# A change to a kernel

A Trainium2 kernel in raw Bass. Each change is traced through the code before it is run; then its result is given, and at the end why.

## The inputs

From the reference program:

~~~python
D_MODEL = 1024
BATCH = 1
SEQ = 1024
DEPTH = 1
MEM_LEN = 256
EPS = 1e-6
D_MIX = D_MODEL
D_CONV = D_MIX // 2
CONV_HEADS = 8
CONV_WIDTH = 31
D_SSM = D_MIX - D_CONV
SSM_GROUP = 16
N_SSM_GROUPS = D_SSM // SSM_GROUP
SSM_STATE = 64
N_XHEADS = 4
XHEAD_DIM = D_MODEL // N_XHEADS
N_EXPERT_GROUPS = 4
EXPERTS_PER_GROUP = 8
N_EXPERTS = N_EXPERT_GROUPS * EXPERTS_PER_GROUP
TOP_K = 2
D_EXPERT = D_MODEL // 2
MOE_BLOCK = 128
kernel_name = "hymba_conformer_s5_hmoe_block"
~~~

The reference program's inputs, by name, type and shape:

~~~text
x: float32 [1, 1024, 1024]
mem: float32 [1, 256, 1024]
norm_mix_w: float32 [1, 1024]
w_in: float32 [1, 1024, 1536]
conv_w: float32 [1, 31, 512]
conv_b: float32 [1, 512]
conv_ln_w: float32 [1, 512]
conv_ln_b: float32 [1, 512]
ssm_A_re: float32 [1, 32, 64]
ssm_A_im: float32 [1, 32, 64]
ssm_log_dt: float32 [1, 32]
ssm_B_re: float32 [1, 32, 64, 16]
ssm_B_im: float32 [1, 32, 64, 16]
ssm_C_re: float32 [1, 32, 16, 64]
ssm_C_im: float32 [1, 32, 16, 64]
ssm_D: float32 [1, 32, 16]
ssm_glu_w: float32 [1, 32, 16, 32]
w_out: float32 [1, 1024, 1024]
norm_x_w: float32 [1, 1024]
norm_mem_w: float32 [1, 1024]
xq_w: float32 [1, 1024, 1024]
xk_w: float32 [1, 1024, 1024]
xv_w: float32 [1, 1024, 1024]
xo_w: float32 [1, 1024, 1024]
norm_ffn_w: float32 [1, 1024]
router_group_w: float32 [1, 1024, 4]
router_group_b: float32 [1, 4]
router_expert_w: float32 [1, 1024, 32]
router_expert_b: float32 [1, 4, 8]
moe_w1: float32 [1, 32, 1024, 512]
moe_w3: float32 [1, 32, 1024, 512]
moe_w2: float32 [1, 32, 512, 1024]
final_norm_w: float32 [1024]
~~~

## The kernel

This version passes the check below. Parts that the changes do not touch are left out, as marked.

~~~python
from contextlib import ExitStack
import numpy as np
import concourse.bass as bass
from concourse import mybir
F32 = mybir.dt.float32
F32R = mybir.dt.float32r
I32 = mybir.dt.int32
ALU = mybir.AluOpType
ACT = mybir.ActivationFunctionType
AX = mybir.AxisListType
P = 128
KB = 1024
# ... lines 13 to 22 left out
def hymba_layer(nc, x, mem, norm_mix_w, w_in, conv_w, conv_b, conv_ln_w, conv_ln_b,
# ... lines 24 to 27 left out
    _, S, D = x.shape
    M = mem.shape[1]
    TAPS, DC = conv_w.shape[1:]
    G, NS, CH = B_re.shape[1:]
    NG = router_group_w.shape[2]
    NE = router_expert_w.shape[2]
    EPG = NE // NG
    F = moe_w1.shape[3]
    EPS = 1e-6
    NT = S // P
    KD = D // P
    KC = DC // P
# ... lines 40 to 42 left out
    HD = D // NH
# ... lines 44 to 46 left out
    Q4 = KC
    GQ = P // CH
    PQ = GQ // 2
# ... lines 50 to 56 stand in the diff
    xn_rows = nc.dram_tensor("xn_rows", (S, D), F32, kind="Internal").ap()
    y_rows = nc.dram_tensor("y_rows", (2 * S, D), F32, kind="Internal").ap()
    base = (nc.sbuf_base + 63) // 64 * 64
    def sb(name, kb, shape, dt=F32):
        return nc.alloc_sbuf_tensor_at(name, shape, dt, offset=base + int(kb * KB))
    slab = [sb(f"slab{i}", 16 * i, [P, KD, BANK]) for i in range(3)]
    h = sb("h", 48, [P, NT, D])
# ... lines 64 to 70 left out
    mem_rows = sb("mem_rows", 68, [P, MT, D])
    xT = sb("xT", 80, [P, KD, S])
# ... lines 73 to 76 left out
    conv_acc = yT[:, KC:KD, :]
    c_raw = sb("c_raw", 112, [CH, 2, G * NS])
    PAD = TAPS - 1
    conv_in = sb("conv_in", 128, [P, KC, S + PAD])
    squares = sb("squares", 128, [P, 2, KC, BANK])
    u_perm = sb("u_perm", 144.5, [P, Q4, T, NC])
    b_raw = sb("b_raw", 144.5, [P, 2, NP, CH])
    rows_raw = sb("rows_raw", 146.5, [P, P])
# ... lines 85 to 91 stand in the diff
    phase = [sb("phase0", 172.5, [P, 2, PQ, NC]), sb("phase1", 44, [P, 2, PQ, NC])]
    bpow = sb("bpow", 176.5, [P, 2, PQ, P])
    kern = sb("kern", 180.5, [P, GQ, CH])
# ... lines 95 to 100 left out
    at = [195.25]
    def small(name, shape, dt=F32):
        n = int(np.prod(shape[1:])) * 4
        t = sb(name, at[0], shape, dt)
        at[0] += (n + 31) // 32 * 32 / KB
        assert base + at[0] * KB <= nc.sbuf_usable_end, (name, at[0])
# ... lines 107 to 109 left out
    par = small("par", [P, 5 * KD + 4 * KC])
# ... lines 111 to 117 left out
    stat = small("stat", [P, 3, NT])
# ... lines 119 to 132 left out
    xs = [sb("xs0", 40, [P, D]), sb("xs1", 88, [P, D])]
# ... lines 134 to 146 left out
    at[0] = 160.5
    def late(name, shape, dt=F32):
        n = int(np.prod(shape[1:])) * 4
        t = sb(name, at[0], shape, dt)
        at[0] += (n + 31) // 32 * 32 / KB
        assert at[0] <= 195.25, name
# ... lines 153 to 155 left out
    iota_n = late("iota_n", [P, P])
    assign_no = late("assign_no", [P, 2, NT])
# ... lines 158 to 166 left out
    rank = late("rank", [P, NT, NE])
    over = late("over", [P, NE, 7])
# ... lines 169 to 180 stand in the diff
    meta = late("meta", [P, MAXOV + 1], I32)
    gidx = [late(f"gidx{i}", [P, 1], I32) for i in range(2)]
    sidx = [late(f"sidx{i}", [P, 1], I32) for i in range(2)]
    fin_w = sb("fin_w", 203.25, [P, D])
    NRAW, NSPLIT = 6, 4
    HALF = KD // 2
    raw = [sb(f"raw{i}", 8 * i, [P, HALF, F]) for i in range(NRAW)]
    SPLIT_AT = (128, 144, 96, 112)
    w_hi = [sb(f"w_hi{i}", at_kb, [P, HALF, F], F32R) for i, at_kb in enumerate(SPLIT_AT)]
    w_lo = [sb(f"w_lo{i}", at_kb + 8, [P, HALF, F], F32R) for i, at_kb in enumerate(SPLIT_AT)]
    xg = [sb(f"xg{i}", 80 + 4 * i, [P, D]) for i in range(2)]
# ... lines 192 to 196 left out
    hid_hi = sb("hid_hi", 180, [P, KF, P], F32R)
    hid_lo = sb("hid_lo", 182, [P, KF, P], F32R)
# ... lines 199 to 206 stand in the diff
    bank_full = [sem(f"bank_full{i}") for i in range(8)]
    bank_free = [sem(f"bank_free{i}") for i in range(8)]
    bank_uses = [0] * 8
    use_of = {}
    consts_ready = sem("consts_ready")
    pool_step = sem("pool_step")
# ... lines 213 to 218 stand in the diff
    x_in = [sem(f"x_in{t}") for t in range(NT)]
    mem_in = sem("mem_in")
# ... lines 221 to 267 left out
    xn_out = [sem("xn_out0"), sem("xn_out1")]
# ... lines 269 to 273 left out
    sel_ready = sem("sel_ready")
    sel_used = sem("sel_used")
    class Norm:
        def __init__(self, name, *more):
            self.squares, self.var, self.root, self.rstd = (
                sem(f"{name}_{x}") for x in ("squares", "var", "root", "rstd"))
            if "scaled" in more:
                self.scaled = sem(f"{name}_scaled")
            if "stored" in more:
                self.stored = sem(f"{name}_stored")
    nx, nf = (Norm(n, "scaled", "stored") for n in ("nx", "nf"))
    nm, n1 = (Norm(n, "scaled") for n in ("nm", "n1"))
    n2 = Norm("n2")
    raw_in = [sem(f"raw_in{i}") for i in range(6)]
    hi_ready = sem("hi_ready")
    lo_ready = sem("lo_ready")
    piece_used = sem("piece_used")
    xg_in = [sem("xg_in0"), sem("xg_in1")]
    y_sent = [sem("y_sent0"), sem("y_sent1")]
    gidx_ready = sem("gidx_ready")
    sidx_ready = sem("sidx_ready")
    xg_turned = sem("xg_turned")
# ... lines 296 to 306 left out
    xg_clear = sem("xg_clear")
    rows_moved = sem("rows_moved")
    y_in = [sem(f"y_in{i}") for i in range(NY)]
    comb = sem("comb")
    out_ready = sem("out_ready")
    out_stored = [sem("out_stored0"), sem("out_stored1")]
    def full(eng, key):
        b, n = use_of[key]
        eng.wait_ge(bank_full[b], n)
        return bank[b]
    def wait_for(eng, s, n):
        if not (isinstance(n, int) and n <= 0):
            eng.wait_ge(s, n)
    def linker(eng, step):
        count = [0]
        def link(ins):
            count[0] += 1
            ins.then_inc(step, 1)
            eng.wait_ge(step, count[0])
# ... lines 326 to 328 left out
    slabs = [(w_in[0], 0, 0, None), (w_in[0], BANK, 1, None), (w_in[0], 2 * BANK, 2, None),
             (xk_w[0], 0, 0, ("g", KC - 1, 1)), (xk_w[0], BANK, 1, ("g", KC - 1, 1)),
# ... lines 331 to 340 left out
    with nc.Block() as block:
        @block.tensor
        def _(pe):
            def take(*banks):
                for b in banks:
                    if bank_uses[b]:
                        pe.wait_ge(bank_free[b], bank_uses[b])
            def give(b, ins, key):
                bank_uses[b] += 1
                use_of[key] = (b, bank_uses[b])
                ins.then_inc(bank_full[b], 1)
# ... lines 352 to 358 stand in the diff
                pe.wait_ge(norm.scaled, t + 1)
                take(*banks)
                for c in range(KD):
                    last = turn(bank[banks[c // 4]][:, (c % 4) * P:(c % 4 + 1) * P], src[:, c * P:(c + 1) * P])
                    if c == 3:
                        give(banks[0], last, (key, t, 0))
                bank_uses[banks[1]] += 1
# ... lines 366 to 372 stand in the diff
            give(2, last, "a_raw")
            pe.wait_ge(late_params_in, 16 * 3)
            for ri in range(2):
                for p in range(NP):
# ... lines 377 to 387 stand in the diff
                            last = nc.tensor.matmul(bank[b][:], slab[w][:, k, i * P:(i + 1) * P],
                                                    xT[:, k, half * BANK:(half + 1) * BANK],
# ... lines 390 to 392 left out
            for i in range(KC):
                for half in range(2):
                    b = 4 + half
                    take(b)
                    for k in range(KD):
                        last = nc.tensor.matmul(bank[b][:], slab[2][:, k, i * P:(i + 1) * P],
                                                xT[:, k, half * BANK:(half + 1) * BANK],
                                                start=(k == 0), stop=(k == KD - 1))
                    give(b, last, ("u", i, half))
            for t in range(MT):
                turn_rows(nm, mem_rows[:, t, :], t, (6, 7), "m")
            def setup(q):
# ... lines 405 to 410 left out
                for g2 in range(2):
                    take(g2)
                    rows = slice(g2 * NS, (g2 + 1) * NS)
# ... lines 414 to 439 left out
            def chunk_outputs(q):
# ... lines 441 to 444 left out
                for p in PAIRS:
# ... lines 446 to 448 left out
                    for ri in range(2):
                        for g2 in range(2):
                            rows = slice(g2 * NS, (g2 + 1) * NS)
# ... lines 452 to 479 left out
            def channel_means(src, ready, key):
                for half in range(2):
                    pe.wait_ge(ready, half + 1 if ready is not conv_done else KC)
# ... lines 483 to 525 left out
            pe.wait_ge(yconv_ready, KC)
# ... lines 527 to 556 left out
            for s in range(NT + 2):
# ... lines 558 to 588 left out
                if 0 <= t:
                    pe.wait_ge(nf.stored, t + 1)
# ... lines 591 to 609 left out
            give(1, nc.tensor.matmul(bank[1][:, 0:NT * NE], ones[:], mask, start=True, stop=True), "total")
            take(2)
            pe.wait_ge(sel_ready, 1)
# ... lines 613 to 615 left out
            last.then_inc(sel_used, 1)
            bank_uses[2] += 1
            take(*range(8))
            def turn_tokens(b, n, i):
                pe.wait_ge(xg_in[b], 16 * n)
# ... lines 621 to 623 left out
                last.then_inc(xg_turned, 1)
            def piece_ready(j, k):
                pe.wait_ge(hi_ready, 12 * j + k + 1)
                pe.wait_ge(lo_ready, 12 * j + k + 1)
                return w_hi[k % NSPLIT], w_lo[k % NSPLIT]
            def up(j, k, b, out, half):
# ... lines 630 to 634 left out
                last.then_inc(piece_used, 1)
# ... lines 636 to 640 left out
            def down(j, k, i):
# ... lines 642 to 644 left out
                for part in range(2):
# ... lines 646 to 653 left out
                    last.then_inc(piece_used, 1)
# ... lines 655 to 666 left out
            def next_block(j, s, final=False):
                i, b, k = 2 * j + 1 + s, 1 - s, 4 + 6 * s
                tokens_ready(i)
                up(j, k, b, bank[2][:], 0)
                turn_hidden(i - 1)
                up(j, k + 1, b, bank[2][:], 1)
                down(j, k + 2, i - 1)
                if not final:
                    turn_tokens(s, j + 2, i + 1)
                up(j, k + 4, b, bank[3][:], 0)
                up(j, k + 5, b, bank[3][:], 1)
# ... lines 678 to 682 left out
            for s in range(2):
                next_block(0, s)
            with pe.Fori(1, NE // 2 - 1) as j:
                for s in range(2):
                    next_block(j, s)
            next_block(NE // 2 - 1, 0, final=True)
            last_down(NE // 2 - 1)
            further = pe.value_load(meta[0:1, MAXOV:MAXOV + 1], min_val=0, max_val=MAXOV)
            with pe.Fori(0, MAXOV // 2) as o:
                with pe.If(2 * o < further):
                    turn_tokens(0, NE // 2 + o + 1, NE + 2 * o)
                    first_block(NE // 2 + o)
                    next_block(NE // 2 + o, 0, final=True)
                    last_down(NE // 2 + o)
        @block.sync
        def _(sp):
            def load_slab(n):
                w, c0, place, after = slabs[n]
                if after:
# ... lines 702 to 713 stand in the diff
            load_slab(3)
            load_slab(4)
# ... lines 716 to 740 left out
            for t in range(NT):
                sp.dma_start(h[:, t, :], x_rows[t]).then_inc(x_in[t], 16)
# ... lines 743 to 753 left out
            def load_half(j, k, weights, e, half):
                for part in (hi_ready, lo_ready):
                    wait_for(sp, part, 12 * j + k - NRAW + 1)
                n = HALF * F
                sp.dma_start(raw[k % NRAW][:].rearrange("p c f -> p (c f)"),
                             weights[bass.ds(e, 1)].rearrange("o (p c) f -> p (o c f)", p=P)
                             [:, half * n:(half + 1) * n]).then_inc(raw_in[k % NRAW], 16)
            def load_first(j, e):
                for k, (w, half) in enumerate(((w1, 0), (w1, 1), (w3, 0), (w3, 1))):
                    load_half(j, k, w, e, half)
            def load_next(j, s, e, before):
                for k, (w, n, half) in enumerate(((w1, e, 0), (w1, e, 1), (w2, before, 0), (w2, before, 1),
# ... lines 766 to 770 left out
            for half in range(2):
                full(sp, ("h2", NT - 1, half))
            load_first(0, 0)
            full(sp, ("h2T", NT - 2, 1))
            sp.wait_ge(xn_out[0], 16 * NT // 2)
            for s in range(2):
                load_next(0, s, 1 + s, s)
            with sp.Fori(1, NE // 2 - 1) as j:
                for s in range(2):
# ... lines 780 to 787 stand in the diff
                    e0, e1 = (sp.value_load(meta[0:1, bass.ds(2 * o + b, 1)], min_val=0, max_val=NE - 1)
                              for b in range(2))
# ... lines 790 to 792 left out
            sp.dma_start(fin_w[:], final_norm_w.partition_broadcast(P)).then_inc(final_w_in, 16)
# ... lines 794 to 800 left out
        def _(pool):
            link = linker(pool, pool_step)
            link(nc.gpsimd.memset(ident[:], 0.0))
# ... lines 804 to 812 stand in the diff
            for g in range(GQ):
                for e in range(2):
# ... lines 815 to 817 left out
            pool.wait_ge(nx.squares, NT)
            nc.gpsimd.memset(conv_in[:, :, 0:PAD], 0.0).then_inc(v_ready, 1)
            pool.wait_ge(nx.scaled, NT)
# ... lines 821 to 852 left out
            def tables(q):
# ... lines 854 to 878 left out
                for k, w in enumerate((1, 2, 4)):
# ... lines 880 to 887 left out
                for k in range(7):
                    w = 1 << k
                    power_up([e[:, ri, :, w:2 * w] for ri in range(2)], [e[:, ri, :, 0:w] for ri in range(2)],
                             [ph[:, ri, k, ps].unsqueeze(2).to_broadcast([P, PQ, w]) for ri in range(2)],
                             False, (PQ, w), phase_ready if k == 6 else None, q + 1)
            for i in range(KC):
                gated(i, 0)
                gated(i, 1)
                if i == 1:
# ... lines 897 to 905 stand in the diff
            nc.gpsimd.memset(ones[:], 1.0).then_inc(route_consts, 1)
            iota = dict(allow_small_or_imprecise_dtypes=True)
            nc.gpsimd.iota(iota_n[:], pattern=[[1, P]], base=0, channel_multiplier=0, **iota).then_inc(route_consts, 1)
# ... lines 909 to 914 stand in the diff
                    .then_inc(lo_ready, 1)
            last_token = pool.to_reg(S - 1)
            last_row = pool.to_reg(2 * S - 1)
            def fetch(b):
                pool.sem_inc(rows_moved, 1)
                nc.gpsimd.indirect_dma_start(
                    out=xg[b][:], out_offset=None, in_=xn_rows,
                    in_offset=bass.IndirectOffsetOnAxis(ap=gidx[b][:, 0:1], axis=0),
                    bounds_check=last_token, oob_is_err=False).then_inc(xg_in[b], 16)
            def send(b, i):
                pool.wait_ge(sidx_ready, i + 1)
                pool.wait_ge(yb_ready, i + 1)
                pool.sem_inc(rows_moved, 1)
                nc.gpsimd.indirect_dma_start(
# ... lines 929 to 938 stand in the diff
            for i in (2, 3):
# ... lines 940 to 991 stand in the diff
                nc.scalar.activation(scratch, src, ACT.Square, accum_out=st[:, 0, t:t + 1])\
                    .then_inc(norm.squares, 1)
# ... lines 994 to 996 left out
            def act_scale(norm, dst, src, t, st):
                act.wait_ge(norm.rstd, t + 1)
                nc.scalar.activation(dst, src, ACT.Copy, scale=st[:, 2, t:t + 1]).then_inc(norm.scaled, 1)
            act.wait_ge(x_in[0], 16)
            act_squares(nx, h[:, 0, :], 0, junk_x[:], stat)
            for t in range(NT):
                if t + 1 < NT:
                    act.wait_ge(x_in[t + 1], 16)
                    act_squares(nx, h[:, t + 1, :], t + 1, junk_x[:], stat)
                act_root(nx, t, stat)
# ... lines 1007 to 1010 left out
            act.wait_ge(nx.scaled, NT)
# ... lines 1012 to 1015 left out
            for i in range(KC):
                for half in range(2):
# ... lines 1018 to 1021 left out
                    nc.scalar.activation(conv_a[:], src[:], ACT.Copy).then_inc(conv_a_ready, 1)
                    act.wait_ge(conv_a_ready, n + 1)
                    nc.scalar.sem_inc(bank_free[half], 1)
# ... lines 1025 to 1027 left out
                    nc.scalar.sem_inc(bank_free[2 + half], 1)
            for q in range(NQ):
                for half in range(2):
                    src = full(act, ("u", q, half))
                    nc.scalar.activation(u_perm[:, q, :, half * NC // 2:(half + 1) * NC // 2],
                                         src[:].rearrange("p (c j) -> p j c", j=T), ACT.Copy).then_inc(u_ready, 1)
                    act.wait_ge(u_ready, 2 * q + half + 1)
                    nc.scalar.sem_inc(bank_free[4 + half], 1)
            for t in range(MT):
                for c in range(KD):
                    src = full(act, ("m", t, c // 4))
                    nc.scalar.activation(memT[:, c, t * P:(t + 1) * P], src[:, (c % 4) * P:(c % 4 + 1) * P], ACT.Copy,
                                         scale=par[:, 16 + c:17 + c]).then_inc(memT_ready, 1)
                    if c % 4 == 3:
                        act.wait_ge(memT_ready, t * KD + c + 1)
                        nc.scalar.sem_inc(bank_free[6 + c // 4], 1)
            def read_out(key, dst, src, ready, count, **how):
                b, _ = use_of[key]
                full(act, key)
                nc.scalar.activation(dst, src(bank[b]), how.pop("func", ACT.Copy), **how).then_inc(ready, 1)
                act.wait_ge(ready, count)
                nc.scalar.sem_inc(bank_free[b], 1)
# ... lines 1050 to 1115 left out
            def high_part(key, dst, ready, **how):
                src = full(act, key)
                nc.scalar.activation(dst, src[:], ACT.Copy, **how).then_inc(ready, 1)
# ... lines 1119 to 1141 left out
            for s in range(NT + 2):
                if s < NT:
# ... lines 1144 to 1146 left out
                    for hd in range(NH):
# ... lines 1148 to 1150 left out
                        if hd % 2:
                            act.wait_ge(exp_done, NH * s + hd + 1)
                            nc.scalar.sem_inc(bank_free[hd // 2], 1)
                if s + 1 < NT:
                    turned_high("h1T", s + 1, hT_hi, hT_hi_ready)
                if s + 2 < NT:
                    act_scale(n1, x1s[:], h[:, s + 2, :], s + 2, stat)
                t = s - 1
                if 0 <= t < NT:
# ... lines 1160 to 1162 left out
                    act_squares(nf, h[:, t, :], t, junk[:], stat)
                    act_root(nf, t, stat)
                    if t >= 2:
                        full(act, ("h2T", t - 2, 1))
                        act.wait_ge(xn_out[t % 2], 16 * (t // 2))
                    act_scale(nf, xs[t % 2][:], h[:, t, :], t, stat)
                    act.wait_ge(nf.scaled, t + 1)
                    act.dma_start(xn_rows[t * P:(t + 1) * P, :], xs[t % 2][:]).then_inc(xn_out[t % 2], 16)
                t = s - 2
                if 0 <= t:
# ... lines 1173 to 1186 stand in the diff
            def gate_of(j, k):
                act.wait_ge(piece_used, 12 * j + k)
                nc.scalar.activation(gate_act[:], bank[2][:], ACT.Silu).then_inc(gate_ready, 1)
            def hidden_high(i):
                act.wait_ge(hid_turned, i + 1)
                nc.scalar.activation(hid_hi[:].rearrange("p f n -> p (f n)"), bank[4][:], ACT.Copy)\
                    .then_inc(hid_hi_ready, 1)
            def rows_out(j, k, b):
                act.wait_ge(piece_used, 12 * j + k)
                wait_for(act, y_sent[b], 16 * j)
# ... lines 1197 to 1204 stand in the diff
                split_high(j, 5)
                tokens_high(1, 2 * j + 1)
                split_high(j, 6)
                split_high(j, 7)
            def next_block(j, s, final=False):
                i, k = 2 * j + 1 + s, 4 + 6 * s
                hidden_high(i - 1)
                split_high(j, k + 4)
                gate_of(j, k + 2)
                split_high(j, k + 5)
                split_high(j, k + 6)
                rows_out(j, k + 4, s)
                split_high(j, k + 7)
                if not final:
                    tokens_high(s, i + 1)
                    split_high(j, k + 8)
                    split_high(j, k + 9)
# ... lines 1222 to 1229 stand in the diff
            with act.Fori(1, NE // 2 - 1) as j:
                for s in range(2):
                    next_block(j, s)
            next_block(NE // 2 - 1, 0, final=True)
            last_down(NE // 2 - 1)
# ... lines 1235 to 1240 stand in the diff
            act.wait_ge(comb, 1)
            act_squares(n2, h[:, 0, :], 0, junk_f[:], stat)
            for t in range(NT):
                if t + 1 < NT:
                    act.wait_ge(comb, t + 2)
                    act_squares(n2, h[:, t + 1, :], t + 1, junk_f[:], stat)
                act_root(n2, t, stat)
        @block.vector
        def _(dve):
            link = linker(dve, dve_step)
            V = nc.vector
            def ts(out, a, s1, s2, op0, op1=ALU.bypass):
                return V.tensor_scalar(out, a, s1, s2, op0, op1)
            def stt(out, a, s, b, op0, op1):
                return V.scalar_tensor_tensor(out=out, in0=a, scalar=s, in1=b, op0=op0, op1=op1)
            def tt(out, a, b, op):
                return V.tensor_tensor(out, a, b, op)
            def frees(key, ins):
                ins.then_inc(bank_free[use_of[key][0]], 1)
            def dve_var(norm, t, st):
                dve.wait_ge(norm.squares, t + 1)
                ts(st[:, 1, t:t + 1], st[:, 0, t:t + 1], 1.0 / D, EPS, ALU.mult, ALU.add).then_inc(norm.var, 1)
            def dve_rstd(norm, t, st):
                dve.wait_ge(norm.root, t + 1)
                V.reciprocal(st[:, 2, t:t + 1], st[:, 1, t:t + 1]).then_inc(norm.rstd, 1)
            def dve_store(norm, key, dst, t, c0):
                for b in range(2):
                    src = full(dve, (key, t, b))
                    w = par[:, c0 + 4 * b:c0 + 4 * b + 4].unsqueeze(2).to_broadcast([P, 4, P])
# ... lines 1270 to 1290 stand in the diff
            full(dve, "a_raw")
            link(V.tensor_copy(t16[:, 0:3], bank[2][:, 0:3 * NP].rearrange("p (i n) -> p i n", n=NP)))
            V.sem_inc(bank_free[2], 1)
            full(dve, "c_raw")
            c_turned = bank[3][:].rearrange("p (r n h) -> p r n h", r=2, n=NP)
            link(V.tensor_copy(ct[:, 0], c_turned[:, 0]))
            link(ts(ct[:, 1], c_turned[:, 1], -1.0, None, ALU.mult))
            V.sem_inc(bank_free[3], 1)
# ... lines 1299 to 1301 left out
            def expm1_poly(out, f):
                link(ts(out, f, 1.0 / 5040, None, ALU.mult))
                for c in (1.0 / 720, 1.0 / 120, 1.0 / 24, 1.0 / 6, 0.5, 1.0):
                    link(stt(out, out, c, f, ALU.add, ALU.mult))
            link(ts(z(3), ldt, LOG2E, ROUND, ALU.mult, ALU.add))
            link(ts(z(3), z(3), ROUND, None, ALU.subtract))
            link(stt(z(4), z(3), -LN2_HI, ldt, ALU.mult, ALU.add))
# ... lines 1309 to 1324 left out
            ts(z(4), z(4), -PI_LOW, PI_LOW, ALU.max, ALU.min).then_inc(trig_in, 1)
# ... lines 1326 to 1346 left out
            dve.wait_ge(late_params_in, 16 * 3)
# ... lines 1348 to 1370 left out
            V.sem_inc(setup_ready, 1)
# ... lines 1372 to 1384 left out
            def rotate(q):
# ... lines 1386 to 1394 left out
                V.sem_inc(bank_free[6], 1)
                V.sem_inc(bank_free[7], 1)
# ... lines 1397 to 1414 left out
                V.sem_inc(states_ready, 1)
# ... lines 1416 to 1419 left out
            def gated(q):
                for jh in range(2):
# ... lines 1422 to 1428 left out
                    V.sem_inc(bank_free[use_of[("glu", q, jh, 0)][0]], 1)
# ... lines 1430 to 1432 left out
            for half in range(2):
# ... lines 1434 to 1437 left out
                V.sem_inc(bank_free[use_of[("mean", half)][0]], 1)
# ... lines 1439 to 1441 left out
            for half in range(2):
                src = full(dve, ("lnvar", half))
                ts(ln_var[:, half], src[:], EPS, None, ALU.add).then_inc(ln_v, 1)
                dve.wait_ge(ln_v, half + 1)
                V.sem_inc(bank_free[use_of[("lnvar", half)][0]], 1)
# ... lines 1447 to 1459 left out
            def low_part(key, dst, high, ready, made, counts, scale=None):
# ... lines 1461 to 1469 left out
                V.sem_inc(bank_free[use_of[key][0]], 1)
# ... lines 1471 to 1480 left out
            for t in range(NT):
                dve.wait_ge(x_in[t], 32)
                for half in range(2):
# ... lines 1484 to 1487 left out
                    V.sem_inc(bank_free[use_of[("h1", t, half)][0]], 1)
# ... lines 1489 to 1499 left out
            for s in range(NT + 2):
# ... lines 1501 to 1518 left out
                if 0 <= t < NT:
                    for half in range(2):
# ... lines 1521 to 1524 left out
                        V.sem_inc(bank_free[use_of[("h2", t, half)][0]], 1)
# ... lines 1526 to 1564 left out
            total = bank[1][:, 0:NT * NE].rearrange("p (t e) -> p t e", e=NE)
# ... lines 1566 to 1568 left out
            V.sem_inc(bank_free[1], 1)
            full(dve, "rank")
            link(tt(rank[:], bank[0][:, 0:NT * NE].rearrange("p (t e) -> p t e", e=NE), offs[:, 0:NT], ALU.add))
            V.sem_inc(bank_free[0], 1)
            further, upto_e, shift_e, first_e = ev[:, 0], ev[:, 1], ev[:, 2], ev[:, 3]
# ... lines 1574 to 1578 left out
            link(tt(shift_e, shift_e, iota_n[:, 0:NE], ALU.subtract))
            link(ts(shift_e, shift_e, float(NE - 1), float(P), ALU.add, ALU.mult))
            link(ts(first_e, iota_n[:, 0:NE], float(P), None, ALU.mult))
            link(ts(etmp[:], rank[:], float(P), None, ALU.is_ge))
            link(tt(etmp[:], etmp[:], shift_e.unsqueeze(1).to_broadcast([P, NT, NE]), ALU.mult))
            link(tt(rank[:], rank[:], etmp[:], ALU.add))
            link(tt(rank[:], rank[:], first_e.unsqueeze(1).to_broadcast([P, NT, NE]), ALU.add))
            for k in range(2):
                link(tt(etmp[:], rank[:], pick[:, k], ALU.mult))
                link(V.tensor_reduce(out=posf[:, 0, k], in_=etmp[:], axis=AX.X, op=ALU.add))
            link(V.tensor_copy(posi[:, 0], posf[:, 0]))
            link(ts(posi[:, 1], posi[:, 0], 7, None, ALU.logical_shift_right))
            link(ts(posi[:, 0], posi[:, 0], P - 1, None, ALU.bitwise_and))
            link(V.tensor_copy(posf[:], posi[:]))
            def spread(a, n):
                return a.rearrange("p k t -> p (k t)").unsqueeze(2).to_broadcast([P, 2 * NT, n])
            def count(n):
# ... lines 1596 to 1602 stand in the diff
            link(stt(slotv[:, 1], slots, -1.0, slotv[:, 0], ALU.add, ALU.add))
# ... lines 1604 to 1615 stand in the diff
                dve.wait_ge(xg_in[b], 16 * n)
                copy_rows(0, gidx[b], block, gidx_ready)
            def weigh_tokens(i):
                dve.wait_ge(xg_turned, i + 1)
                for half in range(2):
                    w = par[:, 48 + 4 * half:52 + 4 * half].unsqueeze(2).to_broadcast([P, 4, P])
# ... lines 1622 to 1628 left out
            def split_low(j, k):
                dve.wait_ge(hi_ready, 12 * j + k + 1)
                tt(w_lo[k % NSPLIT][:], raw[k % NRAW][:], w_hi[k % NSPLIT][:].bitcast(F32), ALU.subtract)\
                    .then_inc(lo_ready, 1)
            def gate_up(j, k, i):
                dve.wait_ge(gate_ready, i + 1)
                dve.wait_ge(piece_used, 12 * j + k)
# ... lines 1636 to 1656 left out
            def next_block(j, s, gather=False, final=False):
                i, k = 2 * j + 1 + s, 4 + 6 * s
                hidden_low(i - 1)
                split_low(j, k + 4)
                scatter_rows(j, s)
                split_low(j, k + 5)
                split_low(j, k + 6)
                if gather:
                    next_gather(s, j + 2, i + 3)
                if not final:
                    weigh_tokens(i + 1)
                split_low(j, k + 7)
                if not final:
                    tokens_low(s, i + 1)
                    split_low(j, k + 8)
                gate_up(j, k + 6, i)
                if not final:
                    split_low(j, k + 9)
            def last_down(j):
                hidden_low(2 * j + 1)
# ... lines 1677 to 1702 stand in the diff
            def combine(t):
                dve.wait_ge(y_in[t % NY], 16 * (t // NY + 1))
# ... lines 1705 to 1720 stand in the diff
         "ssm_D", "ssm_glu_w", "w_out", "norm_x_w", "norm_mem_w", "xq_w", "xk_w", "xv_w", "xo_w",
         "norm_ffn_w", "router_group_w", "router_group_b", "router_expert_w", "router_expert_b",
# ... lines 1723 to 1735 left out
~~~

## The check

Each version is built for the chip and then run in the instruction-level simulator with its race detector on. The run must end, and the outputs must be finite and agree with the reference within bounds. A version can fail by a data race, a semaphore race, a deadlock, NaN or inf, wrong values, a read of memory that it has not written, or a refusal by the build. The simulator fills memory that was never written with NaN and refuses most reads of bytes that still belong to an earlier tile.

## Change 1, to the kernel above

~~~diff
--- before.py
+++ after.py
@@ -50,7 +50,7 @@
     NP = G // 2
     NR = NG + NE
     MAXOV = 2 * S // P
-    NB = NE + MAXOV
+    NB = NE + MAXOV + 2
     assert CH * T == P and 2 * NS == P and NC == P and S == 2 * BANK and D == 2 * BANK
     u_bounce = nc.dram_tensor("u_bounce", (Q4, GQ, CH, T, NC), F32, kind="Internal").ap()
     y_bounce = nc.dram_tensor("y_bounce", (Q4, GQ, CH, T, NC), F32, kind="Internal").ap()
@@ -85,7 +85,7 @@
     taps_raw = sb("taps_raw", 147, [P, P])
     a_raw = sb("a_raw", 147.5, [NP, 3, P])
     dt_raw = sb("dt_raw", 149, [NP, 2])
-    xs0 = [sb(f"xs0_{i}", 150 + 4 * i, [P, D]) for i in range(2)]
+    xs0 = [sb(f"xs0_{i}", at_kb, [P, D]) for i, at_kb in enumerate((150, 154, 164.5, 168.5))]
     lift = [sb("lift0", 160.5, [P, 2, PQ, P]), sb("lift1", 32, [P, 2, PQ, P])]
     toep = [sb("toep0", 164.5, [P, GQ, P]), sb("toep1", 36, [P, GQ, P])]
     readout = [sb("readout0", 168.5, [P, 2, PQ, P]), sb("readout1", 40, [P, 2, PQ, P])]
@@ -169,12 +169,12 @@
     ev = late("ev", [P, 5, NE])
     posi = late("posi", [P, 2, 2, NT], I32)
     posf = late("posf", [P, 2, 2, NT])
-    row_of = sb("row_of", 88, [P, 2 * NT, P])
-    block_of = sb("block_of", 188, [P, 2 * NT, NB])
+    row_of = sb("row_of", 176, [P, 2 * NT, P], F32R)
+    block_of = sb("block_of", 188, [P, 2 * NT, NB], F32R)
     slotv = late("slotv", [P, 2, NB])
     ovcmp = late("ovcmp", [P, MAXOV, NE])
     ovf = late("ovf", [P, MAXOV + 1])
-    assert at[0] <= 188
+    assert at[0] <= 176
     at[0] = 192
     gates = late("gates", [P, NT, 2])
     rows_of_block = late("rows_of_block", [P, 2, NB], I32)
@@ -199,8 +199,8 @@
     yb = [sb("yb0", 184, [P, D]), sb("yb1", 92, [P, D])]
     NY = 4
     ytile = [sb(f"ytile{i}", 80 + 8 * i, [P, 2, D]) for i in range(NY)]
-    otile = [sb(f"otile{i}", 112 + 4 * i, [P, D]) for i in range(2)]
-    junk_f = sb("junk_f", 120, [P, D])
+    otile = [sb(f"otile{i}", 112 + 4 * i, [P, D]) for i in range(4)]
+    junk_f = sb("junk_f", 128, [P, D])
     bank = [nc.alloc_psum_tensor(f"bank{i}", [P, BANK], F32) for i in range(8)]
     def sem(name):
         return nc.alloc_semaphore(name)
@@ -213,6 +213,7 @@
     dve_step = sem("dve_step")
     act_step = sem("act_step")
     params_in = sem("params_in")
+    poles_in = sem("poles_in")
     late_params_in = sem("late_params_in")
     braw_in = sem("braw_in")
     glu_in = sem("glu_in")
@@ -352,7 +353,7 @@
             def turn(out, src, n=P):
                 return nc.tensor.transpose(out, src, ident[0:n, 0:n])
             pe.wait_ge(consts_ready, 1)
-            pe.wait_ge(params_in, 16 * 12)
+            pe.wait_ge(params_in, 16 * 9)
             give(0, turn(bank[0][:, 0:48], rows_raw[0:48, :], 48), "par")
             give(1, turn(bank[1][:, 0:TAPS * KC], taps_raw[0:TAPS * KC, :], TAPS * KC), "taps")
             def turn_rows(norm, src, t, banks, key):
@@ -366,7 +367,8 @@
                 use_of[(key, t, 1)] = (banks[1], bank_uses[banks[1]])
                 last.then_inc(bank_full[banks[1]], 1)
             for t in range(NT):
-                turn_rows(nx, xs0[t % 2], t, (4, 5) if t % 2 else (6, 7), "x")
+                turn_rows(nx, xs0[t % 4], t, (4, 5) if t % 2 else (6, 7), "x")
+            pe.wait_ge(poles_in, 16 * 3)
             pe.wait_ge(consts_ready, 3)
             for i in range(3):
                 last = turn(bank[2][:, i * NP:(i + 1) * NP], a_raw[:, i, :], NP)
@@ -377,11 +379,12 @@
                     o = (ri * NP + p) * CH
                     last = turn(bank[3][:, o:o + CH], c_raw[:, ri, p * P:(p + 1) * P], CH)
             give(3, last, "c_raw")
-            pe.wait_ge(nx.stored, NT)
             for n in range(2):
                 slab_loaded(pe, n)
             for i in range(KC):
                 for half in range(2):
+                    if i == 0:
+                        pe.wait_ge(nx.stored, (half + 1) * NT // 2)
                     for w, b in ((0, half), (1, 2 + half)):
                         take(b)
                         for k in range(KD):
@@ -702,12 +705,18 @@
                     full(sp, after)
                 sp.dma_start(slab[place][:], col_major(w, c0, BANK)).then_inc(slab_in[place], 16)
             x_rows = x[0].rearrange("(t p) d -> t p d", p=P)
-            for t in range(4):
+            for t in range(NT):
                 sp.dma_start(h[:, t, :], x_rows[t]).then_inc(x_in[t], 16)
+            sp.dma_start(a_raw[:, 0, :], A_re[0].rearrange("(n g) p -> n (g p)", g=2)).then_inc(poles_in, 16)
+            sp.dma_start(a_raw[:, 1, :], A_im[0].rearrange("(n g) p -> n (g p)", g=2)).then_inc(poles_in, 16)
+            sp.dma_start(dt_raw[:], log_dt[0].rearrange("(n g) -> n g", g=2)).then_inc(poles_in, 16)
             load_slab(0)
-            for t in range(4, NT):
-                sp.dma_start(h[:, t, :], x_rows[t]).then_inc(x_in[t], 16)
             load_slab(1)
+            sp.dma_start(c_raw[:, 0, :].rearrange("h (g p) -> h g p", p=NS),
+                         C_re[0].rearrange("g h p -> h g p")).then_inc(late_params_in, 16)
+            sp.dma_start(c_raw[:, 1, :].rearrange("h (g p) -> h g p", p=NS),
+                         C_im[0].rearrange("g h p -> h g p")).then_inc(late_params_in, 16)
+            sp.dma_start(par[:, 48:56], norm_ffn_w[0].rearrange("(p c) -> p c", p=P)).then_inc(late_params_in, 16)
             load_slab(2)
             sp.wait_ge(nx.scaled, 7)
             sp.dma_start(mem_rows[:], mem[0].rearrange("(t p) d -> p t d", p=P)).then_inc(mem_in, 16)
@@ -780,8 +789,7 @@
                     load_next(j, s, 2 * j + 1 + s, 2 * j + s)
             load_next(NE // 2 - 1, 0, NE - 1, NE - 2)
             load_last(NE // 2 - 1, NE - 1)
-            full(sp, "total")
-            sp.wait_ge(gidx_ready, 1)
+            sp.wait_ge(gidx_ready, 3)
             further = sp.value_load(meta[0:1, MAXOV:MAXOV + 1], min_val=0, max_val=MAXOV)
             with sp.Fori(0, MAXOV // 2) as o:
                 with sp.If(2 * o < further):
@@ -804,9 +812,16 @@
             nc.gpsimd.affine_select(out=ident[:], in_=ident[:], compare_op=ALU.not_equal, fill=1.0, base=0,
                                     pattern=[[-1, P]], channel_multiplier=1).then_inc(consts_ready, 1)
             nc.gpsimd.memset(means[:], 1.0 / DC).then_inc(consts_ready, 1)
+            for w, r in ((norm_mix_w, 0), (norm_x_w, 8), (norm_mem_w, 16), (norm_ffn_w, 24)):
+                pool.dma_start(rows_raw[r:r + KD, :], w[0].rearrange("(c p) -> c p", p=P)).then_inc(params_in, 16)
+            for i, w in enumerate((conv_b, conv_ln_w, conv_ln_b, ssm_D.rearrange("a g c -> a (g c)"))):
+                pool.dma_start(rows_raw[32 + 4 * i:36 + 4 * i, :],
+                               w[0].rearrange("(c p) -> c p", p=P)).then_inc(params_in, 16)
+            pool.dma_start(taps_raw[0:TAPS * KC, :], conv_w[0].rearrange("k (c p) -> (k c) p", p=P))\
+                .then_inc(params_in, 16)
             for ri, b in enumerate((B_re, B_im)):
                 pool.dma_start(b_raw[:, ri], b[0].rearrange("(n g) p h -> (g p) n h", g=2)).then_inc(braw_in, 16)
-            pool.wait_ge(params_in, 16 * 12)
+            pool.wait_ge(poles_in, 16 * 3)
             nc.gpsimd.tensor_copy(a_raw[:, 2, :].rearrange("n (g p) -> n g p", g=2),
                                   dt_raw[:].unsqueeze(2).to_broadcast([NP, 2, NS])).then_inc(consts_ready, 1)
             link(nc.gpsimd.memset(glu_lhs[:], 0.0))
@@ -897,9 +912,7 @@
                     tables(0)
             for q in range(1, NQ):
                 tables(q)
-            full(pool, ("router", NT - 1))
-            for b in range(2):
-                pool.wait_ge(xn_out[b], 16 * NT // 2)
+            full(pool, ("s", NT - 1, 1))
             link(nc.gpsimd.memset(upper[:], 1.0))
             nc.gpsimd.affine_select(out=upper[:], in_=upper[:], compare_op=ALU.is_gt, fill=0.0, base=0,
                                     pattern=[[1, P]], channel_multiplier=-1).then_inc(route_consts, 1)
@@ -909,6 +922,8 @@
             nc.gpsimd.iota(assign_no[:], pattern=[[1, 2], [2 * P, NT]], base=1, channel_multiplier=2, **iota)\
                 .then_inc(route_consts, 1)
             nc.gpsimd.iota(limits[:], pattern=[[P, 7]], base=P, channel_multiplier=0, **iota).then_inc(route_consts, 1)
+            for b in range(2):
+                nc.gpsimd.memset(xg[b][:], 0.0).then_inc(xg_clear, 1)
             for k in range(NSPLIT):
                 pool.wait_ge(hi_ready, k + 1)
                 nc.gpsimd.tensor_tensor(out=w_lo[k][:], in0=raw[k][:], in1=w_hi[k][:].bitcast(F32), op=ALU.subtract)\
@@ -929,10 +944,9 @@
                     out=y_rows, out_offset=bass.IndirectOffsetOnAxis(ap=sidx[b][:, 0:1], axis=0),
                     in_=yb[b][:], in_offset=None,
                     bounds_check=last_row, oob_is_err=False).then_inc(y_sent[b], 16)
-            pool.wait_ge(sel_used, 1)
+            pool.wait_ge(xg_clear, 2)
             for b in range(2):
-                nc.gpsimd.memset(xg[b][:], 0.0).then_inc(xg_clear, 1)
-            pool.wait_ge(xg_clear, 2)
+                pool.wait_ge(xn_out[b], 16 * NT // 2)
             for b in range(2):
                 pool.wait_ge(gidx_ready, b + 1)
                 fetch(b)
@@ -940,52 +954,39 @@
                 pool.wait_ge(gidx_ready, i + 1)
                 pool.wait_ge(xg_turned, i - 1)
                 fetch(i % 2)
-            with pool.Fori(0, NE // 2 - 2) as j:
+            with pool.Fori(0, NE // 2 - 1) as j:
                 for b in range(2):
                     send(b, 2 * j + b)
                     pool.wait_ge(gidx_ready, 2 * j + b + 5)
                     pool.wait_ge(xg_turned, 2 * j + b + 3)
                     fetch(b)
-            for i in range(NE - 4, NE):
+            for i in range(NE - 2, NE):
                 send(i % 2, i)
             further = pool.value_load(meta[0:1, MAXOV:MAXOV + 1], min_val=0, max_val=MAXOV)
             with pool.Fori(0, MAXOV // 2) as o:
                 with pool.If(2 * o < further):
                     for b in range(2):
-                        pool.wait_ge(gidx_ready, NE + 2 * o + b + 1)
+                        pool.wait_ge(gidx_ready, NE + 2 * o + b + 3)
+                        pool.wait_ge(xg_turned, NE + 2 * o + b + 1)
                         fetch(b)
                     for b in range(2):
                         send(b, NE + 2 * o + b)
                     for b in range(2):
                         pool.wait_ge(y_sent[b], 16 * (NE // 2 + 1) + 16 * o)
+                        pool.wait_ge(xg_in[b], 16 * (NE // 2 + 2) + 16 * o)
             for b in range(2):
                 pool.wait_ge(y_sent[b], 16 * (NE // 2))
+                pool.wait_ge(xg_in[b], 16 * (NE // 2 + 1))
             nc.gpsimd.memset(pool_mark[:], 0.0).then_inc(over_done, 1)
             out_rows = out[0].rearrange("(t p) d -> t p d", p=P)
             for t in range(NT):
                 pool.wait_ge(out_ready, t + 1)
-                pool.dma_start(out_rows[t], otile[t % 2][:]).then_inc(out_stored[t % 2], 16)
+                pool.dma_start(out_rows[t], otile[t % 4][:]).then_inc(out_stored[t % 2], 16)
             for b in range(2):
                 pool.wait_ge(out_stored[b], 16 * NT // 2)
         @block.scalar
         def _(act):
             link = linker(act, act_step)
-            rows = ((norm_mix_w, 0), (norm_x_w, 8), (norm_mem_w, 16), (norm_ffn_w, 24))
-            for w, r in rows:
-                act.dma_start(rows_raw[r:r + KD, :], w[0].rearrange("(c p) -> c p", p=P)).then_inc(params_in, 16)
-            for i, w in enumerate((conv_b, conv_ln_w, conv_ln_b, ssm_D.rearrange("a g c -> a (g c)"))):
-                act.dma_start(rows_raw[32 + 4 * i:36 + 4 * i, :],
-                               w[0].rearrange("(c p) -> c p", p=P)).then_inc(params_in, 16)
-            act.dma_start(taps_raw[0:TAPS * KC, :], conv_w[0].rearrange("k (c p) -> (k c) p", p=P))\
-                .then_inc(params_in, 16)
-            act.dma_start(a_raw[:, 0, :], A_re[0].rearrange("(n g) p -> n (g p)", g=2)).then_inc(params_in, 16)
-            act.dma_start(a_raw[:, 1, :], A_im[0].rearrange("(n g) p -> n (g p)", g=2)).then_inc(params_in, 16)
-            act.dma_start(dt_raw[:], log_dt[0].rearrange("(n g) -> n g", g=2)).then_inc(params_in, 16)
-            act.dma_start(c_raw[:, 0, :].rearrange("h (g p) -> h g p", p=NS),
-                           C_re[0].rearrange("g h p -> h g p")).then_inc(late_params_in, 16)
-            act.dma_start(c_raw[:, 1, :].rearrange("h (g p) -> h g p", p=NS),
-                           C_im[0].rearrange("g h p -> h g p")).then_inc(late_params_in, 16)
-            act.dma_start(par[:, 48:56], norm_ffn_w[0].rearrange("(p c) -> p c", p=P)).then_inc(late_params_in, 16)
             def act_squares(norm, src, t, scratch, st):
                 if t > 0:
                     act.wait_ge(norm.squares, t)
@@ -1173,14 +1174,20 @@
                     read_out(("router", t), logits[:, t, :], lambda b: b[:, 0:NR], logit_ready, t + 1)
                 if s < NT:
                     turned_high("pT", s, pT_hi, pT_hi_ready)
+            def split_high(j, k):
+                act.wait_ge(raw_in[k % NRAW], 16 * (2 * j + k // NRAW + 1))
+                wait_for(act, piece_used, 12 * j + k - NSPLIT + 1)
+                nc.scalar.activation(w_hi[k % NSPLIT][:], raw[k % NRAW][:], ACT.Copy).then_inc(hi_ready, 1)
+            for half in range(2):
+                full(act, ("h2", NT - 1, half))
+            for k in range(2):
+                split_high(0, k)
             act.wait_ge(rexp_in, 1)
             nc.scalar.activation(gsel[:, 0], gsel[:, 0], ACT.Exp).then_inc(rexp_out, 1)
             act.wait_ge(rexp_in, 2)
             nc.scalar.activation(col[:, 6], col[:, 6], ACT.Exp).then_inc(rexp_out, 1)
-            def split_high(j, k):
-                act.wait_ge(raw_in[k % NRAW], 16 * (2 * j + k // NRAW + 1))
-                wait_for(act, piece_used, 12 * j + k - NSPLIT + 1)
-                nc.scalar.activation(w_hi[k % NSPLIT][:], raw[k % NRAW][:], ACT.Copy).then_inc(hi_ready, 1)
+            for k in range(2, NSPLIT):
+                split_high(0, k)
             def tokens_high(b, i):
                 act.wait_ge(xw_ready, i + 1)
                 nc.scalar.activation(x_hi[b][:], xw[:], ACT.Copy).then_inc(x_hi_ready, 1)
@@ -1197,8 +1204,6 @@
                 nc.scalar.activation(yb[b][:, 0:BANK], bank[5][:], ACT.Copy)
                 nc.scalar.activation(yb[b][:, BANK:D], bank[6][:], ACT.Copy).then_inc(yb_ready, 1)
             def first_block(j):
-                for k in range(NSPLIT):
-                    split_high(j, k)
                 tokens_high(0, 2 * j)
                 split_high(j, 4)
                 gate_of(j, 2)
@@ -1222,8 +1227,6 @@
             def last_down(j):
                 hidden_high(2 * j + 1)
                 rows_out(j, 12, 1)
-            for half in range(2):
-                full(act, ("h2", NT - 1, half))
             first_block(0)
             for s in range(2):
                 next_block(0, s)
@@ -1235,6 +1238,8 @@
             further = act.value_load(meta[0:1, MAXOV:MAXOV + 1], min_val=0, max_val=MAXOV)
             with act.Fori(0, MAXOV // 2) as o:
                 with act.If(2 * o < further):
+                    for k in range(NSPLIT):
+                        split_high(NE // 2 + o, k)
                     first_block(NE // 2 + o)
                     next_block(NE // 2 + o, 0, final=True)
                     last_down(NE // 2 + o)
@@ -1270,21 +1275,23 @@
                     link(tt(dst[:, 4 * b:4 * b + 4], src[:].rearrange("p (c n) -> p c n", n=P), w, ALU.mult))
                     V.sem_inc(bank_free[use_of[(key, t, b)][0]], 1)
                 V.sem_inc(norm.stored, 1)
-            full(dve, "par")
-            link(V.tensor_copy(par[:, 0:48], bank[0][:, 0:48]))
-            V.sem_inc(bank_free[0], 1)
             dve_var(nx, 0, stat)
-            for t in range(NT + 1):
-                if t < NT:
-                    if t + 1 < NT:
-                        dve_var(nx, t + 1, stat)
-                    dve_rstd(nx, t, stat)
-                    dve.wait_ge(nx.rstd, t + 1)
-                    if t >= 2:
-                        full(dve, ("x", t - 2, 1))
-                    ts(xs0[t % 2][:], h[:, t, :], stat[:, 2, t:t + 1], None, ALU.mult).then_inc(nx.scaled, 1)
-                if t > 0:
-                    dve_store(nx, "x", xT[:, :, (t - 1) * P:t * P], t - 1, 0)
+            for s in range(NT + 3):
+                if s < NT:
+                    if s + 1 < NT:
+                        dve_var(nx, s + 1, stat)
+                    dve_rstd(nx, s, stat)
+                    dve.wait_ge(nx.rstd, s + 1)
+                    if s >= 4:
+                        full(dve, ("x", s - 4, 1))
+                    ts(xs0[s % 4][:], h[:, s, :], stat[:, 2, s:s + 1], None, ALU.mult).then_inc(nx.scaled, 1)
+                t = s - 3
+                if t == 0:
+                    full(dve, "par")
+                    link(V.tensor_copy(par[:, 0:48], bank[0][:, 0:48]))
+                    V.sem_inc(bank_free[0], 1)
+                if t >= 0:
+                    dve_store(nx, "x", xT[:, :, t * P:(t + 1) * P], t, 0)
             full(dve, "taps")
             link(V.tensor_copy(taps[:], bank[1][:, 0:TAPS * KC]))
             V.sem_inc(bank_free[1], 1)
@@ -1596,7 +1603,7 @@
                 return iota_n[:, 0:n].unsqueeze(1).to_broadcast([P, 2 * NT, n])
             tt(row_of[:], count(P), spread(posf[:, 0], P), ALU.is_equal)
             link(tt(block_of[:], count(NB), spread(posf[:, 1], NB), ALU.is_equal))
-            tt(block_of[:], block_of[:], spread(assign_no[:], NB), ALU.mult).then_inc(sel_ready, 1)
+            tt(block_of[:], block_of[:].bitcast(F32), spread(assign_no[:], NB), ALU.mult).then_inc(sel_ready, 1)
             dve.wait_ge(sel_used, 1)
             slots = bank[2][:, 0:NB]
             link(ts(slotv[:, 0], slots, 0.0, float(NO_ROW), ALU.is_equal, ALU.mult))
@@ -1604,12 +1611,6 @@
             V.sem_inc(bank_free[2], 1)
             link(V.tensor_copy(rows_of_block[:, 1], slotv[:, 1]))
             link(ts(rows_of_block[:, 0], rows_of_block[:, 1], 1, None, ALU.logical_shift_right))
-            link(tt(ovcmp[:], iota_n[:, 0:MAXOV].unsqueeze(2).to_broadcast([P, MAXOV, NE]),
-                    upto_e.unsqueeze(1).to_broadcast([P, MAXOV, NE]), ALU.is_ge))
-            link(V.tensor_reduce(out=ovf[:, 0:MAXOV], in_=ovcmp[:], axis=AX.X, op=ALU.add))
-            link(ts(ovf[:, 0:MAXOV], ovf[:, 0:MAXOV], float(NE - 1), None, ALU.min))
-            link(V.tensor_copy(ovf[:, MAXOV:MAXOV + 1], ev[:, 1, NE - 1:NE]))
-            link(V.tensor_copy(meta[:], ovf[:]))
             def copy_rows(which, dst, block, ready):
                 V.tensor_copy(dst[:], rows_of_block[:, which, bass.ds(block, 1)]).then_inc(ready, 1)
             def next_gather(b, n, block):
@@ -1677,26 +1678,31 @@
                 scatter_rows(j, 1)
             copy_rows(0, gidx[0], 0, gidx_ready)
             copy_rows(0, gidx[1], 1, gidx_ready)
+            link(tt(ovcmp[:], iota_n[:, 0:MAXOV].unsqueeze(2).to_broadcast([P, MAXOV, NE]),
+                    upto_e.unsqueeze(1).to_broadcast([P, MAXOV, NE]), ALU.is_ge))
+            link(V.tensor_reduce(out=ovf[:, 0:MAXOV], in_=ovcmp[:], axis=AX.X, op=ALU.add))
+            link(ts(ovf[:, 0:MAXOV], ovf[:, 0:MAXOV], float(NE - 1), None, ALU.min))
+            link(V.tensor_copy(ovf[:, MAXOV:MAXOV + 1], ev[:, 1, NE - 1:NE]))
+            link(V.tensor_copy(meta[:], ovf[:]))
             next_gather(0, 1, 2)
+            dve.wait_ge(raw_in[(NSPLIT - 1) % NRAW], 32)
             first_block(0, gather=True)
             for s in range(2):
                 next_block(0, s, gather=True)
-            with dve.Fori(1, NE // 2 - 2) as j:
+            with dve.Fori(1, NE // 2 - 1) as j:
                 for s in range(2):
                     next_block(j, s, gather=True)
-            for s in range(2):
-                next_block(NE // 2 - 2, s)
             next_block(NE // 2 - 1, 0, final=True)
             last_down(NE // 2 - 1)
             count = dve.value_load(meta[0:1, MAXOV:MAXOV + 1], min_val=0, max_val=MAXOV)
             with dve.Fori(0, MAXOV // 2) as o:
                 with dve.If(2 * o < count):
                     j = NE // 2 + o
-                    for b in range(2):
-                        next_gather(b, j, 2 * j + b)
                     for k in range(NSPLIT):
                         split_low(j, k)
                     first_block(j)
+                    for b in range(2):
+                        next_gather(b, j + 1, 2 * j + 2 + b)
                     next_block(j, 0, final=True)
                     last_down(j)
             dve.wait_ge(final_w_in, 16)
@@ -1705,16 +1711,17 @@
                 link(stt(h[:, t, :], ytile[t % NY][:, 0], gates[:, t, 0:1], h[:, t, :], ALU.mult, ALU.add))
                 stt(h[:, t, :], ytile[t % NY][:, 1], gates[:, t, 1:2], h[:, t, :], ALU.mult, ALU.add).then_inc(comb, 1)
             combine(0)
+            combine(1)
             for t in range(NT):
-                if t + 1 < NT:
-                    combine(t + 1)
+                if t + 2 < NT:
+                    combine(t + 2)
                 dve_var(n2, t, stat)
                 dve_rstd(n2, t, stat)
                 dve.wait_ge(n2.rstd, t + 1)
                 dve.wait_ge(comb, t + 1)
-                if t >= 2:
-                    dve.wait_ge(out_stored[t % 2], 16 * (t // 2))
-                stt(otile[t % 2][:], h[:, t, :], stat[:, 2, t:t + 1], fin_w[:], ALU.mult, ALU.mult)\
+                if t >= 4:
+                    dve.wait_ge(out_stored[t % 2], 16 * (t // 2 - 1))
+                stt(otile[t % 4][:], h[:, t, :], stat[:, 2, t:t + 1], fin_w[:], ALU.mult, ALU.mult)\
                     .then_inc(out_ready, 1)
 NAMES = ["x", "mem", "norm_mix_w", "w_in", "conv_w", "conv_b", "conv_ln_w", "conv_ln_b",
          "ssm_A_re", "ssm_A_im", "ssm_log_dt", "ssm_B_re", "ssm_B_im", "ssm_C_re", "ssm_C_im",
~~~

### Trace

**1. Diff in order.**
- NB becomes 32+16+2 = 50.
- xs0 goes from two to four slots, at 150, 154, 164.5 and 168.5.
- row_of moves from 88 to 176. row_of and block_of become F32R. The late assert becomes 176.
- otile goes from two to four slots (112 to 128). junk_f moves to 128.
- poles_in is new, and params_in is split. Parameter DMAs move from act to sp and pool.
- PE uses `t % 4`, and nx.stored is waited on by halves.
- sp loads all of x first, and later waits gidx_ready 3 in place of "total".
- pool starts routing constants after ("s", NT-1, 1), clears xg earlier, and fetches two blocks further ahead.
- act hoists four splits around the router Exp.
- dve gets a three-stage x pipeline, meta built after two gidx copies, gathers in every main-loop trip, and combine two ahead.
- The out_stored wait becomes `16 * (t // 2 - 1)` from t = 4.

**2. Space.** block_of is 16·50·4 = 3200 bytes, 188 to 191.125, below 192. row_of is 16·128·4 = 8 KiB, 176 to 184. It abuts yb0 at 184 and lies over hid_hi and hid_lo (180 to 184). Those are written only after block turns, which follow the gathers, and DVE reaches the gathers after `dve.wait_ge(sel_used, 1)`. The late region up to 176 has declarations left out, so its total cannot be formed. The four otile slots end at 128, where junk_f begins.

**3. Parameters.** The pool issues 4+4+1 = 9 DMAs on params_in, and PE waits 16·9. sp issues three on poles_in, and both pool and PE wait 16·3, the full total. late_params_in still receives three, waited at 16·3. ident is awaited by consts_ready 1, and a_raw[2] by consts_ready 3. Every reader of the parameter DMAs waits for a complete total, so a partial count cannot release one.

**4. The x pipeline.** Could it lock?
- DVE at s = 0..2 scales tiles 0..2. At s = 3 it scales tile 3, copies par and stores tile 0.
- PE turns tiles 0 and 1 in banks 6,7 and 4,5. Turn 2 needs store 0, which comes at s = 3.
- At s = 4 DVE waits ("x", 0, 1), done. At s = 6 it waits x 2, which needed only store 0. At s = 7 it waits x 3, which needed store 1 at s = 4.
- At s = 8..10 the last three stores run.

Slot s%4 is rewritten only after turn s-4. par waits on pool DMAs with no dependence on DVE. It does not lock.

**5. stored by halves.** At i = 0, half 0, PE waits stored 4 and reads xT columns 0..511, tiles 0..3. Half 1 waits 8. Later i follow on PE. This closes with `(half + 1) * NT // 2`.

**6. mem_rows over h.** mem_rows covers 68 to 76, which is h tiles 5 and 6. `sp.wait_ge(nx.scaled, 7)` covers tiles 0..6, and act's squares precede scaling. Issuing all x loads earlier leaves that wait in place.

**7. Pool's earlier start.** The waits removed are router NT-1 and sel_used, with xn_out moved to just before the fetches. The xg clears write 80 to 88. The old row_of at 88 to 96 is no conflict. What attention keeps at 80 to 88 after the last scores is left out, so nothing is concluded there. xn_out still precedes the first fetch, which reads xn_rows.

**8. lo_ready has two incrementing engines.** Pool makes pieces 0..3, and DVE makes piece 4 on. Could DVE increment first? `dve.wait_ge(raw_in[(NSPLIT - 1) % NRAW], 32)` is raw_in[3] ≥ 32, which is load k = 9. sp issues that load only after lo_ready ≥ 9-6+1 = 4, so pool's four increments come first. Pool's splits need hi_ready, act's splits 0..1 need only raw loads, and 2..3 follow rexp, which DVE supplies before this wait. No cycle appears.

**9. meta.** DVE writes it by linked steps before `next_gather(0, 1, 2)`, the third gidx increment. sp waits gidx_ready 3, so meta is written. The other engines load it after the main blocks.

**10. Gather counts.** gidx blocks are 0 and 1, 2, 3 from first_block, then i+3 for i = 1..30, giving 4..33: 34 in total. Pool fetches 2+2+30 = 34 and last waits gidx_ready 28+1+5 = 34 and xg_turned 32. Each xg_in reaches 17·16, matching the end wait `16 * (NE // 2 + 1)`. In overflow trip o = 0, PE needs xg_in[0] at 16·17, already fetched. DVE writes blocks 34 and 35 after first_block, and pool waits gidx 35, 36 and xg_turned 33, 34. At o = 7 the highest block is 49, below NB = 50. Each fetch into xg[b] follows the turn that awaited the earlier one, so one DMA at a time is open on xg_in[b].

**11. F32R selection.** The assignment numbers run up to 2048, so an integer needs at most 11 significant bits. The multiply reads `block_of[:].bitcast(F32)` and writes F32R. The matmul line is left out. The Trainium skill does not state the F32R mantissa width, so the small integers are only a mild concern.

**12. combine two ahead.** comb counts one per tile. ACT waits comb t+2 before squaring t+1, and DVE supplies combine(0) and combine(1) before t = 0. At t = 0 DVE runs combine(2) and then the variance. ytile has four slots. The sp reload lines are left out.

**13. Output stores.** Four otile slots still share two semaphores: `pool.dma_start(out_rows[t], otile[t % 4][:]).then_inc(out_stored[t % 2], 16)`. Before issuing, the pool waits only out_ready t+1.
- Old form: at t = 2 DVE waited out_stored[0] ≥ 16 before producing tile 2, so store 2 could not be issued until store 0 had finished. One DMA was open per semaphore.
- New form: t = 0..3 have no out_stored wait. DVE gives out_ready 1..4, and the pool issues stores 0, 1, 2 and 3. Stores 0 and 2 are both open on out_stored[0].
- At t = 4 DVE waits 16·(2-1) = 16, meant as "store 0 is done", then overwrites otile[0].

Does anything order store 2's increments after store 0? The pool has no wait on out_stored until its final loop. The Trainium skill's DMA page says each of the 16 engines posts its own +1, that nothing orders DMAs across engines, and that with two in-flight DMAs on one semaphore the wait can pass before the first has landed. Ten increments of store 0 and six of store 2 make 16. The same occurs at t = 5 on out_stored[1], at t = 6 (wait 32, with store 4 possibly open beside store 2) and at t = 7. Nothing printed closes it.

**14. Consequence.** The wait of 16 can be met by different increments. The overwrite of otile[0] beside store 0's read is a data race that follows from the same ambiguity. The final wait of 16·4 is the full total and is sound.

**15. Weighing.** Steps 3 to 12 close on printed lines, apart from the left-out neighbours of steps 2, 7, 11 and 12. Step 13 is structural, since both stores are unordered on every run whatever the timing. The forecast is a semaphore race on out_stored at DVE's t = 4. The remaining chance of a pass rests on the detector treating stores from one queue as completing in order.

Verdict before the run: it fails with a semaphore race (chance of passing: 24 in 100).

### Result

The version failed with a semaphore race.

~~~text
SemaphoreRace: DVE (I-8188) waits for semaphore $254 out_stored0 >= 16, which can be met by Pool (I-4826) (incremented it to 16) and also by Pool (I-4830) (incremented it to 32): on hardware the wait may pass after either.
~~~

## Trying a fix

Step 13 found this: DVE's wait for out_stored0 >= 16 at t = 4 can be met by Pool's store 0 (to 16) or store 2 (to 32). A repair can order the stores sharing a semaphore; Pool waiting before issuing keeps four slots and adds no semaphore.

~~~diff
--- before.py
+++ after.py
@@ -982,4 +982,6 @@
             for t in range(NT):
                 pool.wait_ge(out_ready, t + 1)
+                if t >= 2:
+                    pool.wait_ge(out_stored[t % 2], 16 * (t // 2))
                 pool.dma_start(out_rows[t], otile[t % 4][:]).then_inc(out_stored[t % 2], 16)
             for b in range(2):
~~~

Store 2 is now issued only after all 16 increments of store 0, so its increments come after those that DVE counts at t = 4. The same holds at t = 5, 6 and 7. Pool waits 16, 32 and 48, each met by stores already issued, so no lock arises and the final 64 stands. The remaining risk is a fault the first one hid, perhaps in the moved buffers or the F32R selection. Chance of passing: 82 in 100.

The patched version passed the check.

The run confirms that no wait on `out_stored` is ambiguous in the check any longer; the patched version was not run on a chip. The patch cures the fault: the pool waits 16, 32 and 48 before the later stores on a semaphore. It keeps the four slots and gives up the overlap of two stores on one semaphore, so at most two output stores are open. One semaphore per slot would be another repair, which keeps that overlap, if two more semaphores are free.

## Why change 1 failed

The deciding rule is the Trainium skill's DMA page: with two DMAs in flight on one semaphore, a wait can pass before the first has landed, since engines post +1 independently. By that rule the result on a chip can be wrong: DVE may overwrite `otile[0]` while store 0 still reads it (not run).

Before the change DVE's own wait at t = 2, ahead of `out_ready` 3, kept store 2 behind store 0.

The trace in hindsight. The forecast was right, and step 13 decided it; the message confirms the semaphore and the value. The data race on `otile[0]` in step 14 is the harm behind the same fault: in the patched version DVE's wait of 16 at t = 4 again means that store 0 has ended. The patched version keeps the code of steps 3 to 12, so the check found no fault there, and the F32R doubt of step 11 ended in values within bounds. Step 15 was too broad in saying that only steps 2, 7, 11 and 12 leaned on left-out lines: step 8 leaned on the left-out rest of `load_next` for load k = 9 and on DVE's left-out `rexp_in` lines, and step 10 on the left-out body of `first_block` for block 3.

To carry over. When a change adds buffer slots to a ring, check for each wait on an intermediate count of a completion semaphore that every DMA the wait does not count is ordered after the wait or after the DMAs that it counts; otherwise the count no longer says which DMA has finished.
